# A change to a kernel

A Trainium2 kernel in raw Bass. Each change is traced through the code before it is run; then its result is given, and at the end why.

## The inputs

From the reference program:

~~~python
D_MODEL = 1024
BATCH = 1
SEQ = 512
DEPTH = 1
CHUNK = 64
Q_BLOCK = 128
MIX_WIDTH = D_MODEL
POOL_WIDTH = MIX_WIDTH // 2
POOL_WINDOWS = (2, 4, 8, 16)
POOL_GROUPS = len(POOL_WINDOWS)
POOL_GROUP_DIM = POOL_WIDTH // POOL_GROUPS
ATTN_WIDTH = MIX_WIDTH - POOL_WIDTH
DIFF_HEAD_DIM = 64
V_HEAD_DIM = 2 * DIFF_HEAD_DIM
N_DIFF_HEADS = ATTN_WIDTH // V_HEAD_DIM
IN_WIDTH = POOL_WIDTH + 3 * ATTN_WIDTH
D_FF = 2816
CONV_WIDTH = 3
ROPE_THETA = 10000.0
EPS = 1e-6
PLE_DIM = 256
ATT_HEADS = 8
ATT_HEAD_DIM = 64
KV_LATENT = 128
IDX_HEADS = 8
IDX_HEAD_DIM = 64
TOPK_MAX = 256
ATT_SCALE = ATT_HEAD_DIM ** -0.5
IDX_W_SCALE = (IDX_HEADS ** -0.5) * (IDX_HEAD_DIM ** -0.5)
REL_BUCKETS = 32
REL_MAX_DIST = 128
HG_HEADS = 4
HG_KEY_DIM = 128
HG_VAL_DIM = 128
ATT_WIDTH = ATT_HEADS * ATT_HEAD_DIM
IDX_Q_WIDTH = IDX_HEADS * IDX_HEAD_DIM
HG_KW = HG_HEADS * HG_KEY_DIM
HG_VW = HG_HEADS * HG_VAL_DIM
N_IN = sum(IN_SPLITS)
_drawn_inputs = setup_inputs
def setup_inputs(seed=0):
    out = dict(first_inputs(seed))
    for name, value in second_inputs(seed + 1).items():
        if name != "x":
            out[name + "_2"] = value
    return out
def setup_inputs(seed=0):
    import zlib
    import numpy as np
    out = dict(_drawn_inputs(seed))
    spreads = {}
    factors = {'lambda_k2': 6.949,
     'conv_b': 2.762,
     'rel_bias_2': 4.572,
     'kv_norm_g_2': 3.614,
     'kidx_norm_g_2': 3.128,
     'b_gate_2': 8.0,
     'ffn2_pre_g_2': 2.889,
     'ffn2_post_g_2': 4.305,
     'ple_pre_g_2': 18.262,
     'hgrn_lb_2': 3.087,
     'hgrn_norm_g_2': 4.877,
     'ple_post_g_2': 3.143}
    for name, (base, spread) in spreads.items():
        noise = np.random.default_rng([zlib.crc32(name.encode()), seed]).standard_normal(out[name].shape)
        drawn = base * np.exp(spread * noise) if base else spread * noise
        out[name] = __import__('jax').numpy.asarray(drawn.astype(out[name].dtype))
    for name, factor in factors.items():
        out[name] = (out[name] * factor).astype(out[name].dtype)
    return out
~~~

## The kernel

This version passes the check below. Parts that the changes do not touch are left out, as marked.

~~~python
from contextlib import ExitStack
import numpy as np
import concourse.bass as bass
from concourse import mybir
F32 = mybir.dt.float32
F32R = mybir.dt.float32r
BF16 = mybir.dt.bfloat16
I32 = mybir.dt.int32
ALU = mybir.AluOpType
ACT = mybir.ActivationFunctionType
AX_X = mybir.AxisListType.X
P = 128
T = 512
D = 1024
DC = D // P
FF = 2816
FC = FF // P
QB = T // P
EPS = 1e-6
HEADS = 4
# ... lines 21 to 26 left out
WINDOWS = (2, 4, 8, 16)
# ... lines 28 to 34 left out
BANKS = 4
DOWN_ORDER = [2 * j + half for half in range(2) for j in range(4)]
AUX_BANKS = 3
# ... lines 38 to 52 left out
TILES1 = [(kind, h) for h in range(HEADS) for kind in "qkv"] + [("p", g) for g in range(len(WINDOWS))]
LEAD1 = 3
LEAD2 = TILES2.index("gate0") + 4
STAGES = (("proj1", 16, DC), ("wo", DC, DC), ("up1", 2 * FC, DC), ("down1", 2 * DC, DOWN_CHUNKS),
# ... lines 57 to 65 left out
EARLY = {UNIT[name][0] + 3 for name in ("proj1", "wo", "up1", "up2", "proj2", "branch", "out", "up3", "ple")}
EARLY |= {UNIT["ple"][0] + i for i in (1, 2)}
BLOCKS_OF = [c for _, n, c in STAGES for _i in range(n)]
def spread(first_tile, end_tile, rates):
    steps, at, end = [], first_tile * DC, end_tile * DC
    for rate in rates:
        pieces, left = [], min(rate, end - at)
        while left:
            n = min(left, DC - at % DC)
            pieces.append((at // DC, at % DC, at % DC + n))
            at, left = at + n, left - n
        steps.append(pieces)
    assert at == end, (at, end)
    return steps
# ... lines 80 to 82 left out
FILL1 = spread(LEAD1, len(TILES1), [7] * ATT_STEPS)
# ... lines 84 to 88 left out
FILL2 = spread(LEAD2, len(TILES2), _rates + [
    _left * (e + 1) // HGRN_STEPS - _left * e // HGRN_STEPS for e in range(HGRN_STEPS)])
TILE = {}
_uses = [0] * (BANKS + AUX_BANKS)
# ... lines 93 to 95 left out
def _tiles(name, first, end, over=BANKS, start=0):
    for i in range(first, end):
        _tile(name, i, start + i % over)
_tiles("proj1", 0, 16, 3)
_tiles("attn", 0, HEADS, 1, 3)
_tiles("wo", 0, DC)
_tiles("up1", 0, AUX_BANKS, AUX_BANKS, BANKS)
_tiles("up1", AUX_BANKS, 2 * FC)
_tiles("down1", 0, DC)
_tiles("up2", 0, AUX_BANKS, AUX_BANKS, BANKS)
_tiles("up2", AUX_BANKS, 2 * FC)
_tiles("down2", 0, DC)
_tiles("proj2", 0, TILES2.index("gate0"))
_tiles("proj2", TILES2.index("gate0"), len(TILES2), 2)
# ... lines 110 to 116 stand in the diff
_tiles("pproj", 0, DC)
_tiles("ple", 0, DC)
AUX = {}
def _aux(*name):
    AUX[name] = len(AUX)
# ... lines 122 to 141 left out
for _g in range(len(WINDOWS)):
# ... lines 143 to 146 left out
AFTER2[4].append(("spread", "ckv"))
AFTER2[5] += [("stat", "kidx"), ("wturn", 0)]
AFTER2[6] += [("spread", "kidx"), ("ckvtok", 0)]
# ... lines 150 to 152 left out
_room = TILES2.index("gate0") - 1 - 7
for _s in range(len(IDX_STEPS)):
    AFTER2[7 + _s // 2 * _room // (len(IDX_STEPS) // 2 - 1)].append(("idx", _s))
for _n in AFTER2:
    for _ev in AFTER2[_n]:
        if _ev[0] not in ("stat", "spread"):
# ... lines 159 to 170 left out
STAT = {n: i for i, n in enumerate(
    ["norm1"] + [f"head{h}" for h in range(4)] + ["norm2", "final1", "pre1", "post1", "mixpre", "ckv", "kidx"]
    + [f"hgrn{h}" for h in range(4)] + ["postmix", "pre2", "post2", "plepre", "plepost"])}
SUM = {n: i for i, n in enumerate(n for n in (m.replace("head0", "head").replace("hgrn0", "hgrn") for m in STAT)
                                  if n.rstrip("123") == n or n.rstrip("123") not in ("head", "hgrn"))}
# ... lines 176 to 192 left out
def constants():
    i = np.arange(P)
    ident = np.eye(P, dtype=np.float32)
# ... lines 196 to 224 left out
def two_blocks(nc, ins, spill, bias_rows, out):
    with ExitStack() as ctx:
        base = (nc.sbuf_base + 31) // 32 * 32
        arena_bytes = (nc.sbuf_usable_end - base) // 32 * 32 - 64
        ctx.enter_context(nc.sbuf_tensor("arena", [P, arena_bytes // 4], F32))
# ... lines 230 to 254 left out
        ident = keep("ident", [P, P])
        ones = keep("ones", [P, P])
        sum_sq = keep("sum_sq", [P, T])
        sq = keep("sq", [P, 2, T])
        chunk = keep("chunk", [P, 2, T])
        root = keep("root", [P, 4 * QB])
        inverse = keep("inverse", [P, 4 * QB])
        diagonal = keep("diagonal", [P, T])
        rstd = keep("rstd", [P, T])
# ... lines 264 to 303 left out
        mix_hi = placer(q1_at, q1_at + DC * T * 4)("mix_hi", [P, DC, T], F32R)
        mix_lo = placer(before_softmax, before_softmax + DC * T * 4)("mix_lo", [P, DC, T], F32R)
# ... lines 306 to 366 left out
        bank = [ctx.enter_context(nc.psum_tensor(f"bank{i}", [P, T], F32)) for i in range(8)]
        stat_bank = bank[7]
        def tile_bank(stage, i):
            return bank[TILE[stage, i][0]]
        def aux_bank(*name):
            return bank[BANKS + AUX[name] % AUX_BANKS]
        def tile_sem(stage, i):
            return bank_free[TILE[stage, i][0]]
        def tile_read(stage, i):
            return tile_sem(stage, i), TILE[stage, i][1] + 1
        def tile_done(stage, i):
# ... lines 378 to 383 stand in the diff
            return aux_sem(*name), AUX[name] // AUX_BANKS + 1
        def prm(name, i=0, rows=P):
            return par[0:rows, PARAMS[name][0] + i:PARAMS[name][0] + i + 1]
        def sem(name):
            return ctx.enter_context(nc.semaphore(name))
# ... lines 389 to 392 left out
        bank_free = [sem(f"bank_free{i}") for i in range(BANKS + AUX_BANKS)]
        aux_ready = sem("aux_ready")
        aux_free = [sem(f"aux_free{i}") for i in range(AUX_BANKS)]
        head_ready = sem("head_ready")
# ... lines 397 to 403 stand in the diff
        sum_added = sem("sum_added")
        folded_ready = sem("folded_ready")
        head_sq = sem("head_sq")
        chunk_ready = sem("chunk_ready")
# ... lines 408 to 418 left out
        dve_step = sem("dve_step")
# ... lines 420 to 461 left out
        def _(sp):
            def load_unit(src, u, slot, size):
                sp.dma_start(raw[:, slot, 0:size], src).then_inc(raw_loaded[slot], 16)
            def load_stage(name):
                first, n, blocks = UNIT[name]
                src = ins["w_" + name]
# ... lines 468 to 497 left out
            sp.dma_start(ident[:, :], ins["c_ident"]).then_inc(const_loaded, 16)
            sp.dma_start(ones[:, :], ins["c_ones"]).then_inc(const_loaded, 16)
# ... lines 500 to 506 left out
        def _(pool):
            def split_unit(u, size, it=0, per_loop=0):
                slot, half = u % SLOTS, u % SLOTS
                hi, lo, src = w_hi[:, half, 0:size], w_lo[:, half, 0:size], raw[:, slot, 0:size]
                pool.wait_ge(unit_high, u + 1 + it * per_loop)
                pool.tensor_tensor(lo, src, hi.bitcast(F32), ALU.subtract).then_inc(unit_split, 1)
# ... lines 513 to 525 left out
            def make_diff(e):
# ... lines 527 to 532 left out
                src = run[h % 2][:, max(0, l - 6), :].rearrange("p (n c) -> p n c", c=2 * b)
# ... lines 534 to 544 left out
            pool.wait_ge(rstd_ready, STAT["kidx"] + 1)
# ... lines 546 to 566 left out
        def _(pe):
            mm = nc.tensor.matmul
# ... lines 569 to 574 left out
            def unit_blocks(u, n, dst, chunk_at, hi, lo, first, last, it=0, per_loop=0, ready=None,
# ... lines 576 to 578 left out
                for c in range(n):
# ... lines 580 to 583 left out
                    mm(dst[:, :], wh, hi[:, k, :], start=(first and c == 0), stop=False)
                    mm(dst[:, :], wh, lo[:, k, :], start=False, stop=False)
                    step = mm(dst[:, :], wl, hi[:, k, :], start=False, stop=(last and c == n - 1))
# ... lines 587 to 592 left out
            def fill(stage, pieces):
                for t, c0, c1 in pieces:
# ... lines 595 to 598 left out
                    for c in range(c0, c1):
                        cols = slice(c * P, (c + 1) * P)
                        wh, wl = w_hi[:, u % SLOTS, cols], w_lo[:, u % SLOTS, cols]
                        mm(dst[:, :], wh, a_hi[:, c, :], start=(c == 0), stop=False)
                        mm(dst[:, :], wh, a_lo[:, c, :], start=False, stop=False)
                        step = mm(dst[:, :], wl, a_hi[:, c, :], start=False, stop=(c == DC - 1))
                    if c1 == DC:
                        step.then_inc(unit_done, 1)
            def aux_wait(*name):
                n = AUX[name]
                if n >= AUX_BANKS:
                    pe.wait_ge(aux_free[n % AUX_BANKS], n // AUX_BANKS)
                return bank[BANKS + n % AUX_BANKS]
            def sum_columns(source, column=0, start=True, stop=True):
                for j in range(QB):
                    step = mm(stat_bank[:, column + j:column + j + 1], source[:, j * P:(j + 1) * P], ones[:, 0:1],
                              start=start and (stop or j == 0), stop=stop and (start or j == QB - 1))
                return step
            def stat_bank_free(name):
                if STAT[name]:
                    pe.wait_ge(rstd_ready, STAT[name])
            def sum_x(name):
                stat_bank_free(name)
# ... lines 622 to 629 left out
                sum_columns(sum_sq).then_inc(total_ready, 1)
            def sum_head(group, h):
                pe.wait_ge(head_sq, h + {"head": 1, "hgrn": 7}[group])
                if h == 0:
# ... lines 634 to 642 stand in the diff
            def first_three(stage, split, hi=a_hi, lo=a_lo, spread_after=()):
                first = UNIT[stage][0]
                for i in range(3):
                    wait_bank(stage, i)
                pe.wait_ge(unit_split, first + 3)
                for k in range(DC):
                    pe.wait_ge(act_ready, SPLIT[split] + k + 1)
                    for i in range(3):
                        dst, cols = tile_bank(stage, i), slice(k * P, (k + 1) * P)
                        wh, wl = w_hi[:, (first + i) % SLOTS, cols], w_lo[:, (first + i) % SLOTS, cols]
                        mm(dst[:, :], wh, hi[:, k, :], start=(k == 0), stop=False)
                        mm(dst[:, :], wh, lo[:, k, :], start=False, stop=False)
                        step = mm(dst[:, :], wl, hi[:, k, :], start=False, stop=(k == DC - 1))
                        if k == DC - 1:
# ... lines 657 to 664 stand in the diff
                first_three(stage, split)
                if not summed:
                    sum_x(split)
                fill(stage, [(3, 0, 4)])
                spread(split)
                fill(stage, [(3, 4, DC)])
            def folded_tiles(stage):
                first_three(stage, "pre1")
                sum_x("final1")
                pe.wait_ge(sum_added, square_at("pre1", DC - 1) + 1)
                sum_columns(sums["pre1"], QB).then_inc(total_ready, 1)
                fill(stage, [(3, 0, 3)])
                spread("final1")
                fill(stage, [(3, 3, DC)])
# ... lines 679 to 686 stand in the diff
                    first_tiles(stage, split, summed)
                with pe.Fori(0, n // 4 - 1) as it:
                    for j in range(4, 8):
                        wait_bank(stage, j, it)
# ... lines 691 to 702 left out
            def aux1(t):
# ... lines 704 to 706 left out
                if name[0] == "rope":
                    mm(dst[:, :], rot[:, :], unrot[:, name[1] % 2, :], start=True, stop=True).then_inc(aux_ready, 1)
                else:
                    for j in range(QB):
                        step = pe.transpose(dst[:, j * P:(j + 1) * P], v1t[name[1] % 2][:, j * P:(j + 1) * P],
                                            ident[:, :])
                    step.then_inc(aux_ready, 1)
            first_three("proj1", "norm1")
# ... lines 715 to 717 left out
            for a in range(ATT_STEPS + 2):
                if a == 0:
                    fill("proj1", [(3, 0, 4)])
                    spread("norm1")
# ... lines 722 to 724 left out
                if a < ATT_STEPS:
# ... lines 726 to 729 left out
                    for n, dst in enumerate(scores):
                        rows = slice(64 * n, 64 * n + 64)
                        mm(dst[:, 0:end], q1[rows, h, i * P:end], k1[rows, h, 0:end], start=True, stop=False)
                    for dst in scores:
                        mm(dst[:, end - 64:end], neg_row[0:1, :], one_row[0:1, :], start=False,
# ... lines 735 to 739 left out
                if 1 <= a <= ATT_STEPS:
                    dst = aux_wait("turn", a - 1)
                    pe.wait_ge(attn_ready, a)
                    for j in range((a - 1) % QB + 1):
                        step = pe.transpose(dst[:, j * P:(j + 1) * P], attn[:, (a - 1) % 2, j * P:(j + 1) * P],
                                            ident[:, :])
                    step.then_inc(aux_ready, 1)
                if a < 2:
                    dst = aux_wait("bias", a)
                    cols = slice(0, T) if a == 0 else slice(T, BIAS_COLS)
                    mm(dst[0:DSA_HEADS, 0:cols.stop - cols.start], rel[:, :], onehot[:, cols], start=True,
                       stop=True).then_inc(aux_ready, 1)
                if a >= 2:
# ... lines 753 to 759 left out
                    for j in range(i + 1):
                        step = mm(dst[:, i * P:(i + 1) * P], v1[:, j, h, :], attn_t[:, b % 2, j * P:(j + 1) * P],
# ... lines 762 to 764 left out
                if a >= 6 and a % QB == 2:
                    sum_head("head", (a - 6) // QB)
                if a == ATT_STEPS:
                    for g in range(len(WINDOWS)):
# ... lines 769 to 775 stand in the diff
            down("down1", 0)
            hidden("up2", "pre1", AUX["pool", len(WINDOWS) - 1] + 1)
            down("down2", 1)
            total_x("post1")
            pe.wait_ge(const2_loaded, 16 * 3)
            for i in range(AUX_BANKS):
                wait(tile_read("up2", i))
            for n in range(LEAD2):
# ... lines 784 to 787 left out
                for kind, m in AFTER2[n]:
                    if kind == "stat":
                        pe.wait_ge(head_sq, 5 + (m == "kidx"))
                        stat_bank_free(m)
                        sum_columns(sq[:, int(m == "kidx"), :]).then_inc(total_ready, 1)
                    elif kind == "spread":
                        spread(m)
                    elif kind == "wturn":
                        dst = aux_wait(kind, m)
                        wait(tile_read("proj2", 2))
                        for j in range(QB):
                            step = pe.transpose(dst[:, j * 8:j * 8 + 8], widx_t[0:8, j * P:(j + 1) * P],
                                                ident[0:8, 0:8])
                        step.then_inc(aux_ready, 1)
                    elif kind == "ckvtok":
                        dst = aux_wait(kind, m)
                        pe.wait_ge(norm_ready, 1)
                        for j in range(QB):
                            step = pe.transpose(dst[:, j * P:(j + 1) * P], ckv[:, j * P:(j + 1) * P], ident[:, :])
                        step.then_inc(aux_ready, 1)
                    elif kind == "qlat":
# ... lines 809 to 811 left out
                        mm(dst[:, :], wuk[rows, m // 2, :], qa[rows, (m // 2) % 2, :], start=True,
                           stop=True).then_inc(aux_ready, 1)
                    elif kind == "vturn":
                        dst = aux_wait(kind, m)
                        wait(tile_read("proj2", 11 + m))
                        for j in range(QB):
                            step = pe.transpose(dst[:, j * P:(j + 1) * P], i_t[:, m % 2, j * P:(j + 1) * P],
                                                ident[:, :])
                        step.then_inc(aux_ready, 1)
                    else:
# ... lines 822 to 826 left out
                        mm(dst[:, 0:(i + 1) * P], qidx[rows, h // 2, i * P:(i + 1) * P],
                           kidx[rows, 0:(i + 1) * P], start=True, stop=True).then_inc(aux_ready, 1)
            for a in range(DSA_STEPS + 4):
# ... lines 830 to 859 left out
                if a >= 11 and a % 8 == 3:
# ... lines 861 to 864 left out
                    for n in range(2):
                        step = mm(dst[64 * n:64 * n + 64, :], wuv[:, 2 * t + n, :], olat[:, n, :], start=True,
# ... lines 867 to 869 left out
            def hgrn_out(h):
                wait_bank("hgrn", h)
# ... lines 872 to 875 left out
                dst = tile_bank("hgrn", h)
                for i in range(QB):
# ... lines 878 to 882 left out
                    for n, (j, pairs) in enumerate(blocks):
                        step = mm(dst[:, i * P:(i + 1) * P], v2[:, j, h, :], pairs, start=(n == 0),
                                  stop=(n == len(blocks) - 1))
                step.then_inc(head_ready, 1)
            for h in range(HEADS):
# ... lines 888 to 890 left out
                for j in range(QB):
                    cols = slice(j * P, (j + 1) * P)
                    step = mm(dst[:, cols], hk[:, s, cols], hq[:, s, cols], start=True, stop=True)
                step.then_inc(aux_ready, 1)
                for l, b in enumerate(LEVELS):
# ... lines 896 to 904 left out
                    for j, q0, n, col in pieces:
                        step = mm(dst[:, col:col + n], qk[:, e % 2, j * P:(j + 1) * P], qk[:, e % 2, q0:q0 + n],
# ... lines 907 to 911 left out
                    if h and l == 8:
                        sum_head("hgrn", h - 1)
            hgrn_out(HEADS - 1)
            for i, units in [(0, 1), (2, 0), (1, 1), (3, 2)] + [(i, 1) for i in range(4, 2 * DC)]:
                first = UNIT["branch"][0]
                wait_bank("branch", i)
                chunks = 4 * (i % 2)
                unit_blocks(first + i, 4, tile_bank("branch", i), chunks, a_hi, a_lo, True, True,
# ... lines 920 to 925 stand in the diff
            for i in range(3, DC):
                project("out", i, None, h_hi, h_lo)
            total_x("postmix")
            hidden("up3", "pre2", len(AUX))
            down("down3", 2)
            for i in range(DC):
# ... lines 932 to 934 left out
                if i == 4:
                    spread("post2")
# ... lines 937 to 940 left out
                for c in range(2):
                    cols = slice((2 * (i % 4) + c) * P, (2 * (i % 4) + c + 1) * P)
                    wh, wl = w_hi[:, u % SLOTS, cols], w_lo[:, u % SLOTS, cols]
                    mm(dst[:, :], wh, p_split[:, c, :], start=(c == 0), stop=False)
                    mm(dst[:, :], wh, p_split[:, 2 + c, :], start=False, stop=False)
                    step = mm(dst[:, :], wl, p_split[:, c, :], start=False, stop=(c == 1))
# ... lines 947 to 952 left out
        def _(act):
# ... lines 954 to 966 left out
            def tile_finished(stage, i):
# ... lines 968 to 971 left out
                group = first + 8 * (i // 4)
                if i % 4 == 0:
                    for n in range(4):
                        units_done(group + n + 1)
                units_done(group + 5 + i % 4)
# ... lines 977 to 980 left out
            def square(stage, k, src, made, scale=1.0):
                q = square_at(stage, k)
                wait(made)
                if q >= 2:
                    act.wait_ge(sum_added, q - 1)
                fn(sq[:, q % 2, :], src, ACT.Square, scale=scale).then_inc(sq_ready, 1)
            def take_root(name, width, columns=QB):
                act.wait_ge(total_ready, SUM[name] + 1)
                fn(root[:, 0:columns], stat_bank[:, 0:columns], ACT.Sqrt, bias=prm("eps"), scale=1.0 / width).then_inc(
# ... lines 990 to 992 left out
            def square_head(group, h, src):
                if h >= 2:
                    act.wait_ge(head_summed, h - 1 + (3 if group == "hgrn" else 0))
                fn(sq[:, h % 2, :], src[:, h, :], ACT.Square).then_inc(head_sq, 1)
            def high(c, dst):
                act.wait_ge(chunk_ready, c + 1)
                fn(dst, chunk[:, c % 2, :], ACT.Copy).then_inc(hi_ready, 1)
# ... lines 1000 to 1022 left out
            for dst, name in ((rot[:, :], "c_rot"), (pool_w[:, :, :], "pool_w"), (count[:, :, :], "c_count"),
                              (onehot[:, :], "c_onehot"), (rel[:, :], "rel")):
                src = ins[name].rearrange("p (g c) -> p g c", g=4) if name == "c_count" else ins[name]
                act.dma_start(dst, src).then_inc(const1_loaded, 16)
# ... lines 1027 to 1054 left out
            def keep_values(h):
                act.wait_ge(aux_ready, AUX["vtok", h] + 1)
# ... lines 1057 to 1062 left out
            for a in range(ATT_STEPS + 2):
# ... lines 1064 to 1081 left out
                if 1 <= a <= ATT_STEPS:
                    act.wait_ge(aux_ready, AUX["turn", a - 1] + 1)
# ... lines 1084 to 1086 left out
                if a < 2:
                    act.wait_ge(aux_ready, AUX["bias", a] + 1)
# ... lines 1089 to 1110 left out
            for k in range(DC):
                if k == DC - 1:
                    last_tile_finished("wo")
                else:
                    tile_finished("wo", k)
                wait(tile_read("wo", k))
# ... lines 1117 to 1142 left out
                square("final1", k, x[:, k, :], tile_read("down1", k))
                square("pre1", k, x[:, k, :], tile_read("down1", k), prm("norm_final_g", k))
            unit_high_part(UNIT["up2"][0] + 3)
            act.wait_ge(total_ready, SUM["pre1"] + 1)
            take_root("final1", D)
            act.wait_ge(folded_ready, 1)
            fn(root[:, 0:QB], folded, ACT.Sqrt, bias=prm("eps"), scale=1.0 / D).then_inc(root_ready, 1)
            for n in range(2):
                units_done(UNIT["up2"][0] + n + 1)
            def silus(stage, turn):
                first = UNIT[stage][0]
                slots = [gate, silu]
                def one(i, it=0, per_loop=0):
                    if i > 1:
                        units_done(first + 2 * i + 1, it, 2 * per_loop)
                    act.wait_ge(tile_sem(stage, 2 * i), TILE[stage, 2 * i][1] + 1 + it * (2 * per_loop // BANKS))
# ... lines 1159 to 1176 left out
            def load_bias(h):
                src = bias_rows[h]
# ... lines 1179 to 1194 left out
            for n, name in enumerate(TILES2[:LEAD2]):
# ... lines 1196 to 1204 left out
                elif kind in SPILLED:
# ... lines 1206 to 1209 left out
                    act.wait_ge(spill_made, 1 + [m for m in TILES2 if m[:2] in SPILLED].index(name))
                    act.dma_start(spill[s], spill_slot[s % 2][:, :]).then_inc(spill_out[s % 2], 16)
                for ev, m in AFTER2[n]:
# ... lines 1213 to 1218 left out
                    act.wait_ge(aux_ready, AUX[ev, m] + 1)
# ... lines 1220 to 1241 left out
            for a in range(DSA_STEPS + 4):
                if 2 <= a < DSA_STEPS + 2:
                    b = a - 2
                    act.wait_ge(aux_ready, AUX["turn2", b] + 1)
# ... lines 1246 to 1263 left out
                if 3 <= a < DSA_STEPS + 3 and (a - 3) % QB == QB - 1:
                    h = (a - 3) // QB
                    act.wait_ge(head_ready, HEADS + h + 1)
                    if h >= 2:
                        act.wait_ge(aux_ready, AUX["ya", (h - 2) // 2] + 1)
# ... lines 1269 to 1282 left out
            act.wait_ge(aux_ready, AUX["ya", 3] + 1)
            for h in range(HEADS):
                act.dma_start(hg[:, h, :], spill[4 + h]).then_inc(hg_loaded, 16)
            def keep_head(h):
                act.wait_ge(head_ready, HEADS + DSA_HEADS + h + 1)
                fn(oh[:, h, :], tile_bank("hgrn", h)[:, :], ACT.Copy).then_inc(tile_sem("hgrn", h), 1)
                wait(tile_read("hgrn", h))
                square_head("hgrn", h, oh)
            def keep_far_pairs(h, m):
                if h >= 2:
                    act.wait_ge(head_ready, HEADS + DSA_HEADS + h - 1)
                act.wait_ge(aux_ready, AUX["pair", h, m] + 1)
                src = aux_bank("pair", h, m)
# ... lines 1296 to 1341 left out
            act.wait_ge(aux_ready, len(AUX))
# ... lines 1343 to 1345 left out
            for t in range(4):
                act.wait_ge(chunk_ready, SPLIT["y"] + t + 1)
# ... lines 1348 to 1413 left out
        def _(dve):
            v = nc.vector
            steps = [0]
            def step(ins_, it=0, per_loop=0):
                steps[0] += 1
                ins_.then_inc(dve_step, 1)
                dve.wait_ge(dve_step, steps[0] + (it * per_loop if per_loop else 0))
            def wait(pair):
                dve.wait_ge(pair[0], pair[1])
            def invert(name, columns=QB):
# ... lines 1424 to 1435 stand in the diff
                v.tensor_copy(dst[:, :], stat_bank[:, :]).then_inc(rstd_ready, 1)
# ... lines 1437 to 1460 stand in the diff
                v.tensor_tensor(dst, chunk[:, c % 2, :], hi.bitcast(F32), ALU.subtract).then_inc(act_ready, 1)
            def made(c):
                dve.wait_ge(chunk_ready, c + 1)
            def slot_free(c):
                if c >= 2:
                    dve.wait_ge(act_ready, c - 1)
# ... lines 1467 to 1472 left out
                dve.wait_ge(hi_ready, SPLIT[stage] + k + 1)
                v.scalar_tensor_tensor(a_lo[:, k, :], x[:, k, :], prm(g, k), a_hi[:, k, :].bitcast(F32), ALU.mult,
                                       ALU.subtract).then_inc(act_ready, 1)
            def scaled_done(stage, units):
# ... lines 1477 to 1483 stand in the diff
            def norm_to_split(name, stage, g):
                rsqrt(name)
                c0 = SPLIT[stage]
                for k in range(DC + 1):
                    if k < DC:
                        slot_free(c0 + k)
                        v.scalar_tensor_tensor(chunk[:, (c0 + k) % 2, :], x[:, k, :], prm(g, k), rstd[:, :],
                                               ALU.mult, ALU.mult).then_inc(chunk_ready, 1)
                    if k:
                        made(c0 + k - 1)
# ... lines 1494 to 1521 left out
            def add_tiles(stage, square_stage, split=None, folded_to=None):
                for k in range(DC):
# ... lines 1524 to 1534 left out
                            act_ready, 1)
                    add_square(square_stage, k)
                    if folded_to:
                        add_square(folded_to, k)
# ... lines 1539 to 1545 stand in the diff
                        if last_read is not None:
                            wait(last_read(k))
                        if k >= 2:
                            dve.wait_ge(signal, before + k - 1)
                        factor = rstd if k else stat_bank
                        step(v.scalar_tensor_tensor(chunk[:, k % 2, :], src[:, k, :], prm(g, k), factor[:, :],
                                                    ALU.mult, ALU.mult))
                        v.tensor_tensor(x[:, k, :], x[:, k, :], chunk[:, k % 2, :], ALU.add).then_inc(signal, 1)
                    if k == 0:
                        take_rstd(name)
# ... lines 1556 to 1571 left out
            dve.sem_inc(chunk_ready, DC)
# ... lines 1573 to 1595 left out
            v.tensor_tensor(cos[:, :], cos[:, :], rstd[:, :], ALU.mult).then_inc(cos_scaled, 1)
            v.tensor_tensor(sin[:, :], sin[:, :], rstd[:, :], ALU.mult).then_inc(cos_scaled, 1)
            dve.wait_ge(cos_scaled, 2)
            def take_tile1(t):
# ... lines 1600 to 1603 left out
                if kind == "v":
                    if h >= 2:
                        dve.wait_ge(aux_ready, AUX["vtok", h - 2] + 1)
# ... lines 1607 to 1609 left out
                v.tensor_tensor(dst, tile_bank("proj1", t)[:, :], rstd[:, :], ALU.mult).then_inc(
                    tile_sem("proj1", t), 1)
            def rotate(t):
# ... lines 1613 to 1617 left out
                dve.wait_ge(aux_ready, AUX["rope", r] + 1)
# ... lines 1619 to 1625 left out
            def pool_difference(t):
# ... lines 1627 to 1630 left out
                src, shift, n = pool_in[:, g % 2, :], 1, 0
                while shift < w:
                    to = pool_s[:, n % 2, :]
                    step(v.tensor_tensor(to[:, PAD:], src[:, PAD:], src[:, PAD - shift:PAD + T - shift], ALU.add))
                    src, shift, n = to, 2 * shift, n + 1
# ... lines 1636 to 1646 left out
            for a in range(ATT_STEPS + 1):
                if a < ATT_STEPS:
                    end = (a % QB + 1) * P
                    for n in range(2):
                        s = 2 * (a % 2) + n
                        dve.wait_ge(aux_ready, AUX["score", a, n] + 1)
# ... lines 1653 to 1656 left out
                if a:
# ... lines 1658 to 1661 left out
                    if b >= 2:
                        dve.wait_ge(aux_ready, AUX["turn", b - 2] + 1)
# ... lines 1664 to 1681 left out
            for g in range(4):
                c = SPLIT["mix1"] + g
                dve.wait_ge(aux_ready, AUX["pool", g] + 1)
                slot_free(c)
                step(v.tensor_scalar(chunk[:, c % 2, :], aux_bank("pool", g)[:, :], prm("pool_scale", g), None,
                                     ALU.mult))
                dve.sem_inc(aux_sem("pool", g), 1)
                dve.sem_inc(chunk_ready, 1)
                low(c, mix_lo[:, g, :], mix_hi[:, g, :])
            norm_heads("head", o1, lambda h: prm("attn_norm_g", h), SPLIT["mix1"] + 4, mix_hi, mix_lo)
            dve.wait_ge(unit_split, UNIT["wo"][0] + SLOTS)
            add_tiles("wo", "norm2", ("norm2", "norm_ffn_g"))
# ... lines 1694 to 1700 left out
            def conv_pairs(turn, it=0, skip=0):
# ... lines 1702 to 1704 left out
                for j in range(2):
                    for n, dst in ((0, gate), (1, val)):
# ... lines 1707 to 1709 left out
                        v.tensor_tensor(b[:, :], tile_bank("up1", tile)[:, :], rstd[:, :], ALU.mult).then_inc(
# ... lines 1711 to 1722 left out
                        if n == 0:
                            dve.sem_inc(gate_ready, 1)
# ... lines 1725 to 1738 left out
            conv_pairs(FC // 2 - 1)
            add_tiles("down1", "final1", folded_to="pre1")
            dve.sem_inc(chunk_ready, DC)
            split_unit(UNIT["up2"][0] + 3)
# ... lines 1743 to 1757 stand in the diff
                v.scalar_tensor_tensor(x[:, k, :], x[:, k, :], prm("norm_final_g", k), rstd_mix[:, :], ALU.mult,
                                       ALU.mult).then_inc(x_ready, 1)
            def hiddens(stage, turn):
                first = UNIT[stage][0]
                slots = [gate, silu]
                def pairs(at, it=0, skip=0, finish=()):
                    u0 = first + 4 * at
                    for j in range(2):
# ... lines 1766 to 1768 left out
                        v.tensor_tensor(slots[j][:, :], bank[g][:, :], rstd[:, :], ALU.mult).then_inc(bank_free[g], 1)
# ... lines 1770 to 1772 left out
                        v.tensor_tensor(val[:, :], bank[u][:, :], rstd[:, :], ALU.mult).then_inc(bank_free[u], 1)
# ... lines 1774 to 1807 left out
            hiddens("up2", 1)
            branch_kept("down2", "post1")
            add_branch("post1", "ffn1_post_g", y, lambda k: tile_read("down2", k), x_ready, DC,
                       split=("mixpre", "mix_pre_g"))
# ... lines 1812 to 1818 stand in the diff
                kind, t = name.rstrip("0123456789"), int(name[len(name.rstrip("0123456789")):] or 0)
                wait(tile_done("proj2", n))
                if kind in SPILLED:
                    s = SPILLED[kind] + t
# ... lines 1823 to 1825 left out
                elif kind == "qa":
                    if t >= 2:
                        dve.wait_ge(aux_ready, AUX["qlat", 2 * t - 3] + 1)
                    dst = qa[:, t % 2, :]
                elif kind == "i":
                    if t >= 2:
                        dve.wait_ge(aux_ready, AUX["vturn", t - 2] + 1)
# ... lines 1833 to 1838 left out
            def norm_keys(name):
                n, src, dst, g = {"ckv": (0, ckv_raw, ckv, "kv_norm_g"),
# ... lines 1841 to 1843 left out
                v.scalar_tensor_tensor(dst[:, :], src[:, :], prm(g), rstd[:, :], ALU.mult, ALU.mult).then_inc(
# ... lines 1845 to 1872 left out
            for n in range(TILES2.index("gate0")):
                take_tile2(n)
                for ev, m in AFTER2[n]:
                    if ev == "spread":
                        norm_keys(m)
                    elif ev == "wturn":
                        dve.wait_ge(aux_ready, AUX["wturn", 0] + 1)
# ... lines 1880 to 1908 left out
            for a in range(DSA_STEPS + 4):
                if a < DSA_STEPS:
# ... lines 1911 to 1913 left out
                    dve.wait_ge(aux_ready, AUX["logit", a] + 1)
# ... lines 1915 to 1927 left out
                if 1 <= a <= DSA_STEPS:
                    b = a - 1
                    end, s = (b % QB + 1) * P, b % 2
                    if b >= 2:
                        dve.wait_ge(aux_ready, AUX["turn2", b - 2] + 1)
# ... lines 1933 to 1945 left out
                if a >= 11 and a % 8 == 3:
                    t = (a - 11) // 8
                    dve.wait_ge(aux_ready, AUX["ya", t] + 1)
                    step(v.tensor_copy(ya[:, t, :], aux_bank("ya", t)[:, :]))
                    dve.sem_inc(aux_sem("ya", t), 1)
                    dve.sem_inc(chunk_ready, 1)
            def make_qk(e):
# ... lines 1953 to 1956 left out
                if e >= 2:
                    dve.wait_ge(aux_ready, AUX["pair", (e - 2) // 9, (e - 2) % 9] + 1)
# ... lines 1959 to 1962 left out
            def keep_pairs(name, h, level):
                dve.wait_ge(aux_ready, AUX[name] + 1)
# ... lines 1965 to 2016 left out
            for m in range(DC):
# ... lines 2018 to 2028 left out
                v.tensor_tensor(chunk[:, c % 2, :], gated[:, 0, :], gated[:, 1, :], ALU.add).then_inc(
# ... lines 2030 to 2040 left out
            for c in range(2):
# ... lines 2042 to 2044 left out
                v.tensor_copy(chunk[:, n % 2, :], pe_in[:, c, :]).then_inc(chunk_ready, 1)
# ... lines 2046 to 2052 left out
            for k in range(DC + 1):
                if k < DC:
# ... lines 2055 to 2057 left out
                    v.tensor_tensor(slots[k % 2][:, :], tile_bank("ple", k)[:, :], rstd[:, :], ALU.mult).then_inc(
# ... lines 2059 to 2068 left out
def _units(w, blocks, columns=None):
# ... lines 2070 to 2141 left out
def kernel(**inputs):
# ... lines 2143 to 2146 left out
    ins = {name: nc.dram_tensor(f"in_{name}", a.shape, mybir.dt.from_np(a.dtype), kind="ExternalInput").ap()
           for name, a in arrays.items()}
    spill = nc.dram_tensor("spill", (28, P, T), F32, kind="Internal").ap()
    bias_rows = nc.dram_tensor("bias_rows", (DSA_HEADS, P, BIAS_COLS), F32, kind="Internal").ap()
# ... lines 2151 to 2154 left out
~~~

## The check

Each version is built for the chip and then run in the instruction-level simulator with its race detector on. The run must end, and the outputs must be finite and agree with the reference within bounds. A version can fail by a data race, a semaphore race, a deadlock, NaN or inf, wrong values, a read of memory that it has not written, or a refusal by the build. The simulator fills memory that was never written with NaN and refuses most reads of bytes that still belong to an earlier tile.

## Change 1, to the kernel above

~~~diff
--- before.py
+++ after.py
@@ -110,7 +110,8 @@
 _tiles("olat", 0, DSA_HEADS, 2, 2)
 _tiles("hgrn", 0, HEADS, 2, 2)
 _tiles("branch", 0, 2 * DC)
-_tiles("out", 0, DC)
+_tiles("out", 0, AUX_BANKS, AUX_BANKS, BANKS)
+_tiles("out", AUX_BANKS, DC)
 _tiles("up3", 0, AUX_BANKS, AUX_BANKS, BANKS)
 _tiles("up3", AUX_BANKS, 2 * FC)
 _tiles("down3", 0, DC)
@@ -378,6 +379,11 @@
             if stage.startswith("down"):
                 return unit_done, UNIT[stage][0] + 8 * (i // 4) + 5 + i % 4
             return unit_done, UNIT[stage][0] + i + 1
+        def norm_of(name):
+            group, h = name[:-1], name[-1]
+            if group in ("head", "hgrn"):
+                return group, QB * int(h), bank[BANKS + int(h)]
+            return name, QB * (name == "pre1"), stat_bank
         def aux_sem(*name):
             return aux_free[AUX[name] % AUX_BANKS]
         def aux_read(*name):
@@ -397,7 +403,7 @@
         total_ready = sem("total_ready")
         root_ready = sem("root_ready")
         head_summed = sem("head_summed")
-        diagonal_ready = sem("diagonal_ready")
+        inverse_ready = sem("inverse_ready")
         spread_ready = sem("spread_ready")
         rstd_ready = sem("rstd_ready")
         sq_ready = sem("sq_ready")
@@ -634,9 +640,17 @@
                     stat_bank_free(group + "0")
                 sum_columns(sq[:, h % 2, :], QB * h).then_inc(total_ready if h == HEADS - 1 else head_summed, 1)
             def spread(name):
-                pe.wait_ge(diagonal_ready, STAT[name] + 1)
-                stat_bank_free(name)
-                mm(stat_bank[:, :], ones[:, :], diagonal[:, :], start=True, stop=True).then_inc(spread_ready, 1)
+                group, column, dst = norm_of(name)
+                pe.wait_ge(inverse_ready, SUM[group] + 1)
+                if group == name:
+                    stat_bank_free(name)
+                for j in range(QB):
+                    step = mm(dst[:, j * P:(j + 1) * P], inverse[:, column + j:column + j + 1].broadcast_to([P, P]),
+                              ident[:, :], start=True, stop=True)
+                step.then_inc(spread_ready, 1)
+            def aux_all_free(n):
+                for b in range(AUX_BANKS):
+                    pe.wait_ge(aux_free[b], (n - b + AUX_BANKS - 1) // AUX_BANKS)
             def total_x(name):
                 sum_x(name)
                 spread(name)
@@ -657,8 +671,10 @@
                             step.then_inc(unit_done, 1)
                     if spread_after and k == 0:
                         sum_head("head", HEADS - 1)
-                    if k in spread_after:
-                        spread(f"head{spread_after.index(k)}")
+                        aux_all_free(AUX["pool", len(WINDOWS) - 1] + 1)
+                    for h in range(HEADS):
+                        if spread_after and spread_after[h] == k:
+                            spread(f"head{h}")
             def first_tiles(stage, split, summed=False):
                 if summed:
                     sum_x(split)
@@ -679,8 +695,7 @@
                 spread("pre1")
             def hidden(stage, split, aux_before, summed=False):
                 first, n, blocks = UNIT[stage]
-                for b in range(AUX_BANKS):
-                    pe.wait_ge(aux_free[b], (aux_before - b + AUX_BANKS - 1) // AUX_BANKS)
+                aux_all_free(aux_before)
                 if split == "pre1":
                     folded_tiles(stage)
                 else:
@@ -769,7 +784,7 @@
                         dst = aux_wait("pool", g)
                         pe.wait_ge(pool_ready, g + 1)
                         mm(dst[:, :], pool_w[:, g, :], pool_d[:, g, :], start=True, stop=True).then_inc(aux_ready, 1)
-            first_three("wo", "mix1", mix_hi, mix_lo, spread_after=(1, 2, 3, 4))
+            first_three("wo", "mix1", mix_hi, mix_lo, spread_after=(1, 2, 2, 3))
             for i in range(3, DC):
                 project("wo", i, None, mix_hi, mix_lo)
             hidden("up1", "norm2", AUX["pool", len(WINDOWS) - 1] + 1)
@@ -920,6 +935,7 @@
                             ready=(act_ready, SPLIT["y"] + chunks) if i < 2 else None, units=units)
                 if i == 0:
                     sum_head("hgrn", HEADS - 1)
+                    aux_all_free(len(AUX))
                 for h in range(HEADS) if i == 2 else ():
                     spread(f"hgrn{h}")
             first_three("out", "merged", h_hi, h_lo)
@@ -1424,12 +1440,7 @@
                 dve.wait_ge(root_ready, SUM[name] + 1)
                 if name in LAST_ON_PE:
                     dve.sem_inc(sum_added, 1)
-                step(v.reciprocal(inverse[:, 0:columns], root[:, 0:columns]))
-            def make_diagonal(column=0):
-                v.tensor_tensor(diagonal[:, :].rearrange("p (j t) -> p j t", j=QB),
-                                ident[:, :].rearrange("p (o t) -> p o t", o=1).broadcast_to([P, QB, P]),
-                                inverse[:, column:column + QB].rearrange("p (j o) -> p j o", o=1).broadcast_to(
-                                    [P, QB, P]), ALU.mult).then_inc(diagonal_ready, 1)
+                v.reciprocal(inverse[:, 0:columns], root[:, 0:columns]).then_inc(inverse_ready, 1)
             def take_rstd(name, dst=rstd):
                 n = STAT[name]
                 dve.wait_ge(spread_ready, n + 1)
@@ -1437,24 +1448,20 @@
                 dve.wait_ge(rstd_ready, n + 1)
             def norm_heads(group, src, g, before, hi, lo):
                 invert(group, HEADS * QB)
-                make_diagonal()
                 for h in range(HEADS):
                     c = before + h
-                    take_rstd(f"{group}{h}")
-                    if h + 1 < HEADS:
-                        make_diagonal(QB * (h + 1))
+                    name = f"{group}{h}"
+                    dve.wait_ge(spread_ready, STAT[name] + 1)
+                    slot_free(c)
+                    v.scalar_tensor_tensor(chunk[:, c % 2, :], src[:, h, :], g(h), norm_of(name)[2][:, :], ALU.mult,
+                                           ALU.mult).then_inc(chunk_ready, 1)
+                    made(c)
+                    dve.sem_inc(rstd_ready, 1)
                     if h:
                         low(c - 1, lo[:, 3 + h, :], hi[:, 3 + h, :])
-                    slot_free(c)
-                    if h:
-                        dve.wait_ge(chunk_ready, c)
-                    v.scalar_tensor_tensor(chunk[:, c % 2, :], src[:, h, :], g(h), rstd[:, :], ALU.mult,
-                                           ALU.mult).then_inc(chunk_ready, 1)
-                    made(c)
                 low(before + HEADS - 1, lo[:, 3 + HEADS, :], hi[:, 3 + HEADS, :])
             def rsqrt(name):
                 invert(name)
-                make_diagonal()
                 take_rstd(name)
             def low(c, dst, hi):
                 dve.wait_ge(hi_ready, c + 1)
@@ -1477,7 +1484,6 @@
                 dve.sem_inc(chunk_ready, DC)
                 split_unit(UNIT[units][0] + 3)
                 invert(stage)
-                make_diagonal()
                 if units.startswith("up"):
                     split_unit(UNIT[units][0] + 4)
                 take_rstd(stage)
@@ -1539,7 +1545,6 @@
                     late_splits(stage, k)
             def add_branch(name, g, src, last_read, signal, before, square_stage=None, split=None, units={}):
                 invert(name)
-                make_diagonal()
                 dve.wait_ge(spread_ready, STAT[name] + 1)
                 for k in range(DC + 1):
                     if k < DC:
@@ -1743,15 +1748,15 @@
             invert("final1")
             pre_sum = stat_bank[:, QB:2 * QB]
             dve.wait_ge(total_ready, SUM["pre1"] + 1)
+            dve.wait_ge(inverse_ready, SUM["final1"] + 1)
             step(v.tensor_tensor(folded, pre_sum, inverse[:, 0:QB], ALU.mult))
             v.tensor_tensor(folded, folded, inverse[:, 0:QB], ALU.mult).then_inc(folded_ready, 1)
             dve.wait_ge(folded_ready, 1)
-            make_diagonal()
             take_rstd("final1", rstd_mix)
             dve.wait_ge(root_ready, SUM["pre1"] + 1)
             step(v.reciprocal(inverse[:, QB:2 * QB], root[:, 0:QB]))
-            step(v.tensor_tensor(inverse[:, QB:2 * QB], inverse[:, QB:2 * QB], inverse[:, 0:QB], ALU.mult))
-            make_diagonal(QB)
+            v.tensor_tensor(inverse[:, QB:2 * QB], inverse[:, QB:2 * QB], inverse[:, 0:QB], ALU.mult).then_inc(
+                inverse_ready, 1)
             split_unit(UNIT["up2"][0] + 4)
             take_rstd("pre1")
             def finish_norm(k):
@@ -1812,7 +1817,6 @@
             dve.sem_inc(chunk_ready, DC)
             split_unit(UNIT["proj2"][0] + 3)
             invert("mixpre")
-            make_diagonal()
             take_rstd("mixpre", rstd_mix)
             def take_tile2(n):
                 name = TILES2[n]
~~~

### Trace

1. The hunks in order.
 - Tile table: "out" tiles 0 to 2 move to banks 4, 5, 6, and tiles 3 to 7 stay on banks 0 to 3.
 - `norm_of`: maps a norm name to (group, column of `inverse`, destination bank).
 - Semaphore `diagonal_ready` becomes `inverse_ready`.
 - `spread`: four matmuls per norm with a broadcast column of `inverse` as stationary and `ident` as moving. It waits `inverse_ready` by SUM index. Head norms go to banks 4 to 7.
 - `aux_all_free`: new helper on `aux_free[0..2]`, used in `first_three` for wo, in `hidden`, and before the hgrn spreads.
 - `first_three("wo")`: spreads at k = 1, 2, 2, 3.
 - DVE `invert`: the reciprocal increments `inverse_ready` and is no longer waited for. `make_diagonal` and its calls go.
 - `norm_heads`: reads the spread bank directly and increments `rstd_ready` itself.
 - `scaled_done`, `add_branch`, final1/pre1 and mixpre lose `make_diagonal`. final1/pre1 gain a wait on `inverse_ready`, and the pre1 product increments it.

2. Is the new matmul the same value and legal? A matmul gives `lhsT.T @ rhs`. With lhsT[k, m] = inverse[k] for every m and rhs the identity, out[m, n] = inverse[n], which is the broadcast wanted. Each matmul writes 128 of the 512 fp32 columns in one bank. The Trainium skill's PSUM page says that `first_mm` clears bits and not data, so four independent start/stop writes into one bank keep their values. Both operands are in SBUF, and `ident` is written by the constant load.

3. Do the counts of `inverse_ready` agree? SUM gives norm1 0, head 1, norm2 2, final1 3, pre1 4, post1 5, mixpre 6, ckv 7, kidx 8, hgrn 9, and so on. Each `invert` increments once. pre1 has no `invert`, but its product carries `.then_inc(inverse_ready, 1)`. So `spread("final1")` waits for 4 and `spread("pre1")` for 5, and head0 to head3 all wait for 2. The counts match, and all increments come from DVE.

4. Does any DVE reader of `inverse` now run before the unwaited reciprocal lands? The remaining readers are the folding lines and the pre1 product. The folding is preceded by `dve.wait_ge(inverse_ready, SUM["final1"] + 1)`. The pre1 product follows `step(v.reciprocal(inverse[:, QB:2 * QB], ...))`, which is waited for. The other reads are on PE behind the semaphore.

5. Head norms at wo. head0, head1 and head2 go to banks 4, 5, 6, and head3 goes to bank 7, which is `stat_bank`. Banks 4 to 6 held aux tiles, and `aux_all_free(AUX["pool", 3] + 1)` at k = 0 waits until all of those are read. Bank 7 holds the sixteen sum columns. The square root reads them before `root_ready`, and DVE waits `root_ready` before the reciprocal that raises `inverse_ready` to 2, so the head3 write follows that read.

6. Can k = 1 to 3 block? `act_ready` for chunks 0 to 3 of mix1 comes from the pool `low` calls, which precede `norm_heads`. All four spreads are issued by k = 3. Chunk 4 is finished by the `low` in the h = 1 trip, which needs head1's spread, already issued. No cycle shows. `rstd_ready` is raised once per head after `made(c)`, so it reaches 5 after head3, which is the value `stat_bank_free("norm2")` waits for.

7. The hgrn case. `aux_all_free(len(AUX))` stands after i = 0 and the spreads at i = 2. The "out" tiles then reuse banks 4 to 6, and nothing in `bank_free` records the DVE reads of the spread values. `first_three("out", "merged", ...)` waits `act_ready` for the merged chunks, and DVE makes those after `norm_heads` has read all heads and passed `made(c)`. This holds as far as the printed lines go; the evacuation of the out tiles is left out.

8. The folded norm needs closer reading, because bank 7 holds two things there. PE in `folded_tiles`: `sum_x("final1")` fills columns 0 to 3, `sum_columns(sums["pre1"], QB)` fills columns 4 to 7, then `fill(stage, [(3, 0, 3)])`, then `spread("final1")`. DVE reads columns 4 to 7 as `pre_sum = stat_bank[:, QB:2 * QB]` in `step(v.tensor_tensor(folded, pre_sum, inverse[:, 0:QB], ALU.mult))`.

9. What kept the spread behind that read before? The removed `make_diagonal()` stood after `dve.wait_ge(folded_ready, 1)`, and the old spread waited `diagonal_ready`. So the write to bank 7 came after both folding products had finished. Now `spread("final1")` waits `inverse_ready` ≥ 4, which `invert("final1")` raises before the folding is issued.

10. Does another wait of the spread restore the order? `group == name` holds for final1, so `stat_bank_free("final1")` waits `rstd_ready` ≥ 6 (norm1, four heads, norm2). That was met when norm2 was taken, long before. `fill` with tile 3 precedes the spread. Its waits are left out, but the unit it uses is first + 3, split by `split_unit(UNIT["up2"][0] + 3)` before `invert("final1")`, and its activations are split before that. `folded_ready` is waited for by ACT (before the pre1 root) and DVE only, never by PE in the printed lines.

11. Timing of the two sides. ACT waits `total_ready` for pre1 before `take_root("final1")`, so PE has already issued its sums by the time the reciprocal runs. The reciprocal's increment then releases two parties at once: DVE through its wait on 4, which reads bank 7 columns 4 to 7, and PE through the same value, whose j = 0 matmul writes bank 7 columns 0 to 127. Neither waits for the other. If PE wins, `folded` takes rstd values in place of sums. On either order the same bank and quadrants are accessed by two engines with nothing between them, which the PSUM page names as a collision if the two overlap in time.

12. Is the same shape present elsewhere? For the other norms only the ACT root reads the sums, and `root_ready` comes before the reciprocal. pre1's own spread waits for 5, after the product, and `stat_bank_free("pre1")` waits until final1's spread has been copied out. Only final1 is exposed.

13. Weighing. The hgrn and head bank moves close on the printed waits. The one fault is the unordered PE write of `spread("final1")` against the DVE read of `pre_sum`. A race detector that works from ordering should report it on any schedule, before wrong values could be compared. The forecast is a data race on bank 7.

Verdict before the run: it fails with a data race (chance of passing: 4 in 100).

### Result

The version failed with a data race.

~~~text
PsumBankConflict: PSUM bank conflict (core 0): PE WRITE(bank7) and the earlier DVE READ(bank7) both use PSUM bank 7, partitions 0-31, and nothing orders them: the earlier instruction is DVE instruction #613 and engine PE is only synchronized with DVE instructions through #612.
Prior Instruction I-9814 : DVE TensorTensor wait:S[inverse_ready]>=4 out=[dt.float32@small_71_set+56:[[64, 128], [1, 4]]] in=[dt.float32@bank7_set+4:[[512, 128], [1, 4]], dt.float32@inverse_64_set:[[16, 128], [1, 4]]] op=AluOpType.mult  update:S[dve_step]++1
Current Instruction I-2784 :  PE Matmult wait:S[rstd_ready]>=6 out=[dt.float32@bank7_set:[[512, 128], [1, 128]]] in=[dt.float32@ident_58_set:[[128, 128], [1, 128]], dt.float32@inverse_64_set:[[16, 128], [0, 128]]] start_tensor_calc=True stop_tensor_calc=True tile_size=(128, 128) tile_position=(0, 0) 
~~~

## Trying a fix

Step 11 found it: the message's DVE TensorTensor, #613, reads `pre_sum` (bank7+4) on inverse_ready>=4, and the PE Matmult, waiting rstd_ready>=6, is the first matmul of `spread("final1")`, ordered only through #612. PE must wait for `folded_ready`, raised after both folding products.

~~~diff
--- before.py
+++ after.py
@@ -691,4 +691,5 @@
                 sum_columns(sums["pre1"], QB).then_inc(total_ready, 1)
                 fill(stage, [(3, 0, 3)])
+                pe.wait_ge(folded_ready, 1)
                 spread("final1")
                 fill(stage, [(3, 3, DC)])
~~~

The second folding product raises `folded_ready` after the first was waited for through `step`, so PE is ordered behind the bank 7 read. Folding needs only sums that PE has already issued, so no cycle arises, and the count 1 is the one ACT and DVE use. The remaining risk is a fault that this stop hid in the later hgrn spreads on banks 4 to 6 or the moved "out" tiles, whose evacuation is left out. Chance of passing: 87 in 100.

The patched version passed the check.

The run confirms that the one wait closes the reported conflict and that no further fault shows under the check; the patched version was not run on a chip. The patch cures the fault. It gives up only the overlap of final1's spread with the folding, which the kernel before the change did not have either, and keeps every part of the change. The hgrn and "out" bank moves were tested only together with it.

## Why change 1 failed

The rule that decides the case: two engines' accesses to one PSUM bank and quadrant need an order between them, even at different columns. It comes from the check's message and from the Trainium skill's PSUM page.

Before the change, `make_diagonal()` stood after `dve.wait_ge(folded_ready, 1)`, so `diagonal_ready` held the PE write of bank 7 behind both folding products. `inverse_ready` is raised before them.

A chip could be harmed (not run): PE could overwrite the sums before DVE reads them. The same page also says that such an overlap raises `PSUM_COLLISION` and mostly gives the reader wrong data.

The trace in hindsight. Steps 9 to 11 decided it, and they hold: the value that the spread waits for is raised before the folding is issued, and its `rstd_ready` wait was met earlier.

Recounted: the SUM indices 0 to 9, the wait of 2 for all heads, STAT 5 for norm2 and 6 for final1, and pre1's wait of 5.

Step 7 rested partly on the left-out evacuation of the "out" tiles, and step 10 on the left-out waits in `fill`. The message settles step 10. The patched version's pass shows no fault in the head, hgrn and "out" bank moves under that check, and leaves the chip unsettled there.

To carry over. When a signal is moved to an earlier producer, as from the diagonal to the reciprocal here, list every read and write that the old signal also stood behind, above all those of the PSUM bank that the released matmul overwrites.
